# A change to a kernel

A Trainium2 kernel in raw Bass. Each change is traced through the code before it is run; then its result is given, and at the end why.

## The inputs

From the reference program:

~~~python
D_MODEL = 1024
BATCH = 1
SEQ = 256
DEPTH = 2
N_META = 16
HEAD_DIM = 64
N_Q_HEADS = 8
N_KV_HEADS = 2
GROUP = N_Q_HEADS // N_KV_HEADS
ATTN_WIDTH = N_Q_HEADS * HEAD_DIM
KV_WIDTH = N_KV_HEADS * HEAD_DIM
WINDOW = 128
BLOCK = 128
CONV_CH = D_MODEL // 2
CONV_WIDTH = 31
N_BUCKETS = 32
MAX_DISTANCE = 128
D_FF = 2816
N_EXPERTS = 8
TOP_K = 2
D_EXPERT = 1408
N_DENSE = (DEPTH + 1) // 2
N_MOE = DEPTH // 2
ALPHA = (2 * DEPTH) ** 0.25
BETA = (8 * DEPTH) ** -0.25
LN_EPS = 1e-5
Q_END = ATTN_WIDTH
K_END = Q_END + KV_WIDTH
V_END = K_END + KV_WIDTH
GLU_END = V_END + 2 * CONV_CH
GA_END = GLU_END + D_MODEL
GC_END = GA_END + D_MODEL
IN_WIDTH = GC_END
GRID_W = 64
CTX_LEN = 256
N_MIXERS = 2
N_HEADS = 16
HEAD_DIM_2 = D_MODEL // N_HEADS
NA_KH = 8
NA_KW = 16
NA_QCB = NA_KW
NA_KCB = 2 * NA_KW
WA_KV_HEADS = 4
WA_GROUPS = N_HEADS // WA_KV_HEADS
WA_WINDOW = 128
WA_BLOCK = 128
FFN_RES = 0.5
ROPE_BASE = 10000.0
N_MOD = 9
ALPHA_2 = (2 * DEPTH) ** 0.25
NEG_INF = -1e30
def setup_inputs(seed=0):
    out = dict(first_inputs(seed))
    for name, value in second_inputs(seed + 1).items():
        if name != "x":
            out[name + "_2"] = value
    return out
def setup_inputs(seed=0):
    import zlib
    import numpy as np
    out = dict(_drawn_inputs(seed))
    spreads = {}
    factors = {'conv_b': 4.659,
     'conv_ln_g': 14.112,
     'conv_ln_b': 26.286,
     'sinks': 23.664,
     'ctx_2': 121.39,
     'b_mod_2': 7.934,
     'na_rpb_2': 64.0,
     'wa_sinks_2': 143.894,
     'rel_bias': 2.817,
     'c_ctx_2': 3.21}
    for name, (base, spread) in spreads.items():
        noise = np.random.default_rng([zlib.crc32(name.encode()), seed]).standard_normal(out[name].shape)
        drawn = base * np.exp(spread * noise) if base else spread * noise
        out[name] = __import__('jax').numpy.asarray(drawn.astype(out[name].dtype))
    for name, factor in factors.items():
        out[name] = (out[name] * factor).astype(out[name].dtype)
    return out
~~~

## The kernel

This version passes the check below. Parts that the changes do not touch are left out, as marked.

~~~python
import math
from contextlib import ExitStack, nullcontext
import numpy as np
import concourse.bass as bass
import concourse.mybir as mybir
F32 = mybir.dt.float32
F32R = mybir.dt.float32r
U32 = mybir.dt.uint32
ACT = mybir.ActivationFunctionType
ALU = mybir.AluOpType
AX_X = mybir.AxisListType.X
P = 128
# ... lines 13 to 21 left out
HD = 64
# ... lines 23 to 31 left out
ROPE = [8, 9, 0, 1, 2, 3, 4, 5, 6, 7]
# ... lines 33 to 42 left out
U_ROW, U_AT = 320, 48
# ... lines 44 to 57 left out
MOD_LAYER = MOD_STEPS // 2
# ... lines 59 to 65 left out
C_ID, C_PERM, C_COS, C_SIN = 0, 128, 256, 512
# ... lines 67 to 208 left out
        self.name, self.half, self.source, self.host, self.first = name, half, ph[source], ph[host], first
# ... lines 210 to 231 left out
    last = {n: ph[n].n - KH - KC for n in ("fa0", "fb0", "fa1")}
# ... lines 233 to 237 left out
class Tally:
    def __init__(self, sem):
        self.sem, self.n, self.off = sem, 0, 0
    def inc(self, ins, by=1):
        self.n += by
        ins.then_inc(self.sem, by)
        return ins
    @property
    def value(self):
        return self.n + self.off
def build(nc, ins, out):
# ... lines 249 to 256 left out
    with ctx:
        def sb(name, shape, dt=F32, where=None):
            return (where or ctx).enter_context(nc.sbuf_tensor(name, shape, dt))
        def sem(name):
            return ctx.enter_context(nc.semaphore(name))
# ... lines 262 to 265 left out
        UHF = sb("UH", [P, U_AT + KC * T2], F32R)
        ULF = sb("UL", [P, U_AT + KC * T2], F32R)
        UH1, UL1 = [t[:, U_AT:U_AT + KC * U_ROW].rearrange("p (k t) -> p k t", k=KC) for t in (UHF, ULF)]
        UH2, UL2 = [t[:, U_AT:U_AT + KC * T2].rearrange("p (k t) -> p k t", k=KC) for t in (UHF, ULF)]
# ... lines 270 to 272 left out
        CST = sb("CST", [P, C_END])
# ... lines 274 to 287 left out
        DEN = sb("DEN", [P, 8])
        ESK = sb("ESK", [P, 8])
        RDEN = sb("RDEN", [P, 8])
# ... lines 291 to 295 left out
        FREE = sb("FREE", [P, 16])
        AB = sb("AB", [P, 5, 2, 2, KC])
        GA = sb("GA", [P, 5, 2 * KC])
        with ExitStack() as region:
            HIDH = sb("HIDH", [P, KH, T2], F32R, region)
            HIDL = sb("HIDL", [P, KH, T2], F32R, region)
            SILHT = sb("SILHT", [P, 4, T2], where=region)
            CB = sb("CB", [P, N_EXP, SEQ], where=region)
            MROW = sb("MROW", [P, 2, 256], where=region)
            MRAW = sb("MRAW", [P, W_STEP], where=region)
# ... lines 306 to 313 left out
        SEL = HIDLF[:, 2 * D_EXP:4 * D_EXP].rearrange("p (t c) -> p t c", t=2)
        XV = [t[:, 0:KC * T2].rearrange("p (k a c) -> p k a c", k=KC, a=2) for t in (UHF, ULF)]
        YS = CB[:, :, :].rearrange("p e t -> p (e t)").rearrange("p (b d) -> p b d", b=2)
        YG = [MRAW[:, :].rearrange("p (t d) -> p t d", t=2), YS]
        with ExitStack() as region:
# ... lines 319 to 325 stand in the diff
            CONV = sb("CONV", [P, KCV, L1], where=region)
            KZ = sb("KZ", [P, 2, L1], where=region)
            VZ = sb("VZ", [P, 2, 3 * P], where=region)
            SB1 = sb("SB1", [P, 4, L1], where=region)
            PT1 = sb("PT1", [P, 2, 3 * P + NMETA], where=region)
            AO = sb("AO", [P, 4, L1], where=region)
            OHT = sb("OHT", [NBUCK + 1, 2 * BW], where=region)
            BROW = sb("BROW", [8, 2 * BW], where=region)
            RB = sb("RB", [NBUCK + 1, 8], where=region)
            with ExitStack() as sub:
                Q1 = sb("Q1", [P, 5, L1], where=sub)
                B1 = [sb(f"B1_{q}", [P, 8, n], where=sub) for q, n in enumerate((NMETA, NMETA + P, L1))]
# ... lines 338 to 340 left out
        PSA = ctx.enter_context(nc.psum_tensor("PS", [P, 8, 512], F32))
        PS = [PSA[:, b, :] for b in range(8)]
# ... lines 343 to 348 left out
        IDENT = CST[:, C_ID:C_ID + P]
# ... lines 350 to 380 left out
        s_dve = sem("s_dve")
        s_sc = sem("s_sc")
        s_sb = sem("s_sb")
        s_ex = sem("s_ex")
        s_tp = sem("s_tp")
        s_pt = sem("s_pt")
# ... lines 387 to 393 stand in the diff
        s_vt = sem("s_vt")
        s_vs = sem("s_vs")
        s_nbd = [sem(f"s_nbd{h}") for h in range(2)]
        s_nb = sem("s_nb")
        s_rpb = sem("s_rpb")
# ... lines 399 to 432 left out
        s_rope = sem("s_rope")
# ... lines 434 to 474 left out
        atts = {}
        unit = kvn = its = 0
        for name, nq, groups, inner, values in (
# ... lines 478 to 490 left out
            else:
# ... lines 492 to 500 left out
                a.uh, a.ul = UH2, UL2
            a.sink = name != "na"
# ... lines 503 to 520 left out
        def slot_piece(p, t):
            x = PIECES * GATES_FROM + t + PIECE_SLOTS - 1
            return (p, *divmod(x, PIECES)) if x < p.pieces else (p.next, *divmod(x - p.pieces, PIECES))
        def multiplied(eng, p, s):
            eng.wait_ge(s_pc, p.piece(s, PIECES - 1) + 1)
        def seen_by(a, qt):
            k0, nk = a.keys[qt]
            return k0, nk, [j for j, (c, n) in enumerate(a.vt) if c >= k0 and c + n <= k0 + nk]
        def slot_units(a, t):
            it, r = divmod(t, 4)
            half, r = divmod(r, 2)
            own = ([1, 0] if r == 0 else [2]) if len(a.qts) == 3 else [r]
            units = []
            for x, qt in enumerate(own):
                k0, nk = a.keys[qt]
                at = (0, 0) if x == 0 else (SEQ, 3 * P)
                tiles = [j for j, (c, n) in enumerate(a.vt) if c + n <= nk]
                units.append((2 * (t % 4) + x, it, half, qt, nk, tiles) + at)
# ... lines 539 to 546 stand in the diff
        KEPT = SMALL[0][:, 0:32].rearrange("p (t r e) -> p t r e", t=2, r=2)
        CHOSEN = SMALL[0][:, 32:48].rearrange("p (t e) -> p t e", t=2)
        PLACE = SMALL[0][:, 48:64].rearrange("p (t e) -> p t e", t=2)
        BEYOND = SMALL[0][:, 64:80].rearrange("p (t e) -> p t e", t=2)
        OVER, NTH = SMALL[0][:, 80:88], SMALL[0][:, 88:96]
        PRIOR = SMALL[0][:, 96:160].rearrange("p (e f) -> p e f", e=8)
# ... lines 553 to 575 left out
        def streams_of(r):
            return [(st, t0, nt) for st, (t0, nt) in enumerate(STREAM) if r[0] <= t0 < r[0] + r[1]]
        def mod_steps(name):
            steps = [(s, t, k, r) for s, (t, _, k, r) in enumerate(ph[name].steps) if s >= MOD_FROM[name]]
# ... lines 580 to 613 left out
        def hid_made(p, s):
            _, e, _, r = p.steps[s]
# ... lines 616 to 620 left out
        def _(sp):
# ... lines 622 to 667 left out
            def bias_tiles(layer):
# ... lines 669 to 674 left out
                for q, (q0, nq) in enumerate(((0, NMETA), (NMETA, P), (NMETA + P, P))):
                    nk = q0 + nq
# ... lines 677 to 696 left out
            for i in range(DEPTH):
                in_steps(f"fa{i}", 2 + N_EXP + 4 * i)
                w, p = (ins["w_wa"], ph["waqkv"]) if i else (ins["w_na"], ph["naqkv"])
                for s, (_, _, k, _) in enumerate(p.steps):
# ... lines 701 to 703 left out
                else:
                    for s, (_, _, k, _) in enumerate(ph["wo0"].steps[:RAW_SLOTS]):
                        load(ph["wo0"], s, ins["w_o"][0][k])
                if i == 0:
                    a = atts["na"]
                    sp.wait_ge(s_nas, 16 * 64)
                    sp.wait_ge(s_ul, KC * (U_IDX["naqkv.1"] + 1))
                    for it in range(a.inner):
                        if it >= 2:
                            sp.wait_ge(s_sb, a.unit0 + len(a.qts) * (it - 2) + 2)
                        sp.dma_start(window_bias_of(it), na_bias[it].rearrange("r q a h k -> (r q) a (h k)"))\
                            .then_inc(s_nbd[it % 2], 16)
                if i == 0:
                    for s, (_, _, k, _) in enumerate(ph["wo0"].steps):
# ... lines 718 to 726 left out
        def _(pool):
            pool.memset(ONES[:, :], 1.0 / D).then_inc(s_ms, 1)
            pool.memset(ONESC[:, :], 1.0 / CONVC).then_inc(s_ms, 1)
            pool.memset(EPST[:, 0:1], EPS).then_inc(s_ms, 1)
            pool.memset(FREE[:, 0:1], 0.0).then_inc(s_mpc, 2)
# ... lines 732 to 738 stand in the diff
                for qr in range(4):
                    for h in range(16):
                        src = bass.AP(tensor=rpb_rows.tensor,
                                      offset=h * RPB_R * RPB_C + (7 - qr) * RPB_C + 15,
                                      ap=[[RPB_LEN - 1, 64], [RPB_C, 4], [1, 64]])
                        dst = na_bias[h // 2, qr % 2, :, qr // 2, h % 2, :].rearrange("q (r k) -> q r k", r=4)
                        pool.dma_start(dst, src).then_inc(s_nas, 16)
            def bias_row_copies(layer):
                if layer == 0:
# ... lines 748 to 750 left out
                    pool.dma_start(bias_rows, bias_row.to_broadcast([8, P, 2 * BW])).then_inc(s_browd, 16)
            for i in range(DEPTH):
# ... lines 753 to 756 left out
                for half in range(2):
                    other = 1 - half
                    pool.memset(KZ[other * HD:other * HD + HD, half, :], 0.0).then_inc(s_zero, 1)
                    pool.wait_ge(s_zero, 4 * i + 2 * half + 1)
                    pool.memset(VZ[:, half, :].rearrange("p (j d) -> p j d", d=P)[:, :, other * HD:other * HD + HD], 0.0)\
# ... lines 762 to 765 left out
            def modulate(name, ln, layer, idx, n):
                for c in range(KC):
# ... lines 768 to 770 left out
                    for st, (t0, nt) in enumerate(STREAM):
                        if t0 < NMETA + n:
                            last = pool.tensor_scalar(TMP[:, c % 4, t0 - NMETA:t0 - NMETA + nt], H[:, c, t0:t0 + nt],
                                                      mod(layer, idx + 1, c, st), mod(layer, idx, c, st), ALU.mult, ALU.add)
                    last.then_inc(s_um, 1)
            def tables(layer):
# ... lines 777 to 785 left out
                for hn in named:
# ... lines 787 to 790 left out
                    pool.tensor_scalar(GA[:, hn.table, :], vec(hn.gcol, 2 * KC), ALPHA, None, ALU.mult).then_inc(s_tab, 1)
# ... lines 792 to 812 left out
            def half_residual(hn):
                pool.wait_ge(s_rstd, hn.q + 1)
                for c in range(KC):
                    x = H[:, c, hn.c0:hn.c0 + SEQ]
                    pool.wait_ge(s_hva, hn.base(c + 1))
                    pool.tensor_tensor(x, x, RSTD[:, hn.t], ALU.mult).then_inc(s_hz, 1)
                    pool.wait_ge(s_hz, hn.base(c + 1))
                    pool.tensor_scalar(x, x, GA[:, hn.table, c:c + 1], GA[:, hn.table, KC + c:KC + c + 1],
                                       ALU.mult, ALU.add).then_inc(s_hnew, 1)
# ... lines 822 to 830 left out
            for c in range(KC):
                if c >= 4:
                    pool.wait_ge(s_ul, KC * U_IDX["fa0"] + c - 3)
                pool.tensor_scalar(TMP[:, c % 4, 0:CTX], H[:, c, L1:TALL], mod(0, 1, c, 1), mod(0, 0, c, 1),
                                   ALU.mult, ALU.add).then_inc(s_um, 1)
# ... lines 836 to 843 left out
            for c in range(KC):
                x = H[:, c, L1:TALL]
                pool.tensor_scalar(x, x, ALPHA, None, ALU.mult).then_inc(s_hnew, 1)
# ... lines 847 to 862 left out
        def _(pe):
# ... lines 864 to 967 left out
            def hidden_turn(x):
# ... lines 969 to 971 left out
                pe.transpose(PS[4 + 2 * (x % 2)][:, 0:P], VHB[:, x % 2, :], IDENT).then_inc(s_ht, 1)
# ... lines 973 to 1043 left out
            def turned_pairs(r0, r1):
                for r in range(r0, r1):
                    pe.wait_ge(s_eva, ph["waqkv"].evacs("a", ROPE[r] // 2 + 1))
                    if r >= 2:
                        pe.wait_ge(s_rope, r - 1 if r < ROPE_EARLY else r)
# ... lines 1049 to 1106 left out
            def first_attention(i):
                a, p = atts[f"b{i}"], ph[f"win{i}"]
                def values():
# ... lines 1110 to 1115 left out
                def scores(t):
                    if t >= 2:
                        pe.wait_ge(s_ex, a.unit0 + t - 1)
# ... lines 1119 to 1123 left out
                def turn(t):
                    if t == 0:
                        pe.wait_ge(s_vs, a.kv0 + 1)
                    else:
                        pe.wait_ge(s_pt, a.unit0 + t)
                    pe.wait_ge(s_o, a.unit0 + t + 1)
                    for _, it, half, qt, nk, tiles, at, to in slot_units(a, t):
                        nq = a.qts[qt][1]
                        for x, j in enumerate(tiles):
                            c, nt = a.vt[j]
                            last = pe.transpose(PS[6][0:nt, to + x * P:to + x * P + nq], SB1[0:nq, t % 4, at + c:at + c + nt],
                                                IDENT[0:nq, 0:nq])
                    last.then_inc(s_tp, 1)
                def times_values(t):
# ... lines 1138 to 1140 left out
                    pe.wait_ge(s_pt, a.unit0 + t + 1)
                    units = slot_units(a, t)
                    for y, (_, _, half, qt, _, tiles, _, to) in enumerate(units):
                        q0, nq = a.qts[qt]
                        for x, j in enumerate(tiles):
                            nt = a.vt[j][1]
                            last = pe.matmul(PS[7][:, q0:q0 + nq], VZ[0:nt, half, j * P:(j + 1) * P],
                                             PT1[0:nt, t % 2, to + x * P:to + x * P + nq],
                                             start=t % 4 == 0 and x == y == 0,
                                             stop=t % 4 == 3 and y == len(units) - 1 and x == len(tiles) - 1)
                    last.then_inc(s_pv, 1)
                def slot(t):
                    if t == 0:
                        values()
# ... lines 1155 to 1161 left out
            def attention(name):
                a = atts[name]
                n = len(a.qts)
                def value(v):
                    if v < 2:
# ... lines 1167 to 1173 stand in the diff
                def scores(g):
                    it, qt = divmod(g, n)
                    k0, nk, _ = seen_by(a, qt)
                    if g >= 2:
                        pe.wait_ge(s_ex, a.unit0 + g - 1)
                    if name == "wa" and qt == 0 and it >= 4:
                        pe.wait_ge(s_rope, ROPE_EARLY + it - 3)
                    for half in range(2):
                        r = slice(HD * half, HD * half + HD)
                        last = pe.matmul(PS[2 * (g % 2) + half][:, 0:nk], QKV[r, it, qt * P:(qt + 1) * P],
                                         QKV[r, a.key0 + a.chunk(it), k0:k0 + nk], start=True, stop=True)
# ... lines 1185 to 1191 stand in the diff
                        pe.wait_ge(s_vs, a.kv0 + 2)
                    for half in range(2):
                        for x, j in enumerate(tiles):
                            c = a.vt[j][0] - k0
                            last = pe.transpose(PS[4 + half][:, x * P:(x + 1) * P], SB2[:, 2 * (g % 2) + half, c:c + P], IDENT)
                    last.then_inc(s_tp, 1)
                def times_values(g):
                    it, qt = divmod(g, n)
# ... lines 1200 to 1223 stand in the diff
                scores(1)
                for g in range(a.total + 2):
                    if g + 2 < a.total:
                        scores(g + 2)
                    if g < a.total:
                        turn(g)
                    if 1 <= g <= a.total:
                        times_values(g - 1)
                    if name == "wa" and ROPE_EARLY + g < len(ROPE):
                        turned_pairs(ROPE_EARLY + g, ROPE_EARLY + g + 1)
# ... lines 1234 to 1242 stand in the diff
            pe.matmul(PS[6][0:8, 0:BW], RB[:, :], OHT[:, 0:BW], start=True, stop=True).then_inc(s_brow, 1)
            pe.matmul(PS[7][0:8, 0:BW], RB[:, :], OHT[:, BW:2 * BW], start=True, stop=True).then_inc(s_brow, 1)
            for i in range(DEPTH):
                c0, n = (0, L1) if i == 0 else (NMETA, SEQ)
                slot = first_attention(i)
# ... lines 1248 to 1257 left out
                for s in range(p.n):
                    if s >= 2:
                        pe.wait_ge(s_evd, p.evacs("d", s - 1))
                    for b in range(2):
# ... lines 1262 to 1264 left out
                        there = (s_mixl, (KCV + KC) * i) if b else (s_atl, atts[f"b{i}"].it0)
# ... lines 1266 to 1279 left out
            attention("na")
            pe.wait_ge(s_atl, atts["na"].it0 + 8)
# ... lines 1282 to 1286 left out
            pe.wait_ge(s_rope, 6)
            attention("wa")
            pe.wait_ge(s_atl, atts["wa"].it0 + 8)
# ... lines 1290 to 1294 left out
        def _(act):
# ... lines 1296 to 1301 left out
            for l in range(2):
                act.dma_start(SK1[:, l, :], ins["sinks"][l:l + 1, :].to_broadcast([P, 8])).then_inc(s_const, 16)
            act.dma_start(SK2[:, :], ins["sinks_2"].to_broadcast([P, 16])).then_inc(s_const, 16)
            def high(p, s, h):
                if h == 0:
                    act.wait_ge(s_raw[p.raw(s)], p.loads(s) * 16)
                raw, wh, _ = piece_views(p, s, h)
                if p.piece(s, h) >= PIECE_SLOTS:
                    act.wait_ge(s_pc, p.piece_user(s, h))
                act.activation(wh, raw, ACT.Copy).then_inc(s_hi, 1)
# ... lines 1312 to 1341 left out
            def plain_u(name, c0, n, ln):
                def make(c):
                    act.wait_ge(s_ln, LN_BASE[ln] + c + 1)
                    act.activation(UH1[:, c, c0:c0 + n], H[:, c, c0:c0 + n], ACT.Copy).then_inc(s_uh, 1)
                return 1, make
            def modulated_u(name, c0, n):
                def make(c):
                    act.wait_ge(s_um, UM_IDX[name] * KC + c + 1)
                    act.activation(UH2[:, c, 0:n], TMP[:, c % 4, 0:n], ACT.Copy).then_inc(s_uh, 1)
# ... lines 1351 to 1354 left out
            def mod_out(k):
                act.wait_ge(s_mpc, k + 3)
                act.wait_ge(s_mr[k % 2], (k // 2) * 64 + 16)
                act.activation(MROW[:, k % 2, :], mod_bank(k)[:, 0:256], ACT.Copy).then_inc(s_mev, 1)
# ... lines 1359 to 1372 left out
            def context_input(x):
                for c in context_chunks(x):
                    act.wait_ge(s_um, UM_IDX["fa0"] * KC + c + 1)
                    act.activation(UH2[:, c, SEQ:T2], TMP[:, c % 4, 0:CTX], ACT.Copy).then_inc(s_uh, 1)
            def routed():
                for b in range(4):
                    act.wait_ge(s_htt, b + 1)
                    act.activation(HTH[:, b // 2, 512 * (b % 2):512 * (b % 2) + 512], PS[TOKEN_BANKS[b]][:, :], ACT.Copy).then_inc(s_hth, 1)
# ... lines 1381 to 1384 left out
            def gathered(q, k):
                n = pair_slots(q)
                act.wait_ge(s_xg, KC * q + k + 1)
                act.activation(XV[q % 2][:, k, :, 0:n], PS[1 + 2 * (k % 2)][:, :].rearrange("p (a c) -> p a c", a=2)[:, :, 0:n],
                               ACT.Copy).then_inc(s_xev, 1)
            def hidden(x):
                act.wait_ge(s_ht, x + 1)
                act.activation(VHH[:, x % KH, :], PS[4 + 2 * (x % 2)][:, 0:P], ACT.Copy).then_inc(s_hid, 1)
            def rows_out(v, b):
# ... lines 1394 to 1396 left out
                act.activation(YS[:, v % 2, cols], PS[5 + 2 * b][:, :], ACT.Copy).then_inc(s_yev, 1)
# ... lines 1398 to 1425 left out
            def combined():
                act.wait_ge(s_yg, 64)
                for t in range(2):
                    act.activation(YG[0][:, t, :], YG[0][:, t, :], ACT.Copy, scale=GT[:, t, 2:3]).then_inc(s_ygs, 1)
# ... lines 1430 to 1446 left out
            def in_steps(name, copies=None):
                p = ph[name]
                for s, (t, _, k, (c0, n)) in enumerate(p.steps):
                    if copies:
# ... lines 1451 to 1454 left out
                        act.activation(dsts[1], pair_banks(p, s)[1], ACT.Copy, scale=scale).then_inc(s_eva, 1)
                        ahead(p, s, (1,))
                    elif t == "u" and name != "wo0":
# ... lines 1458 to 1465 left out
                        act.activation(HIDH[:, k, hid_cols((c0, n))], HT[:, k % 2, 0:n], ACT.Copy).then_inc(s_hid, 1)
# ... lines 1467 to 1481 left out
            def copy_step(p, s, dsts, n, scale=1.0):
# ... lines 1483 to 1485 left out
                act.activation(dsts[1], PS[p.bank(s) + 1][:, 0:n], ACT.Copy, scale=scale).then_inc(s_eva, 1)
                ahead(p, s, (1,))
            def first_attention(i):
                a = atts[f"b{i}"]
                def values():
                    act.wait_ge(s_vt, a.kv0 + 1)
# ... lines 1492 to 1496 left out
                    last.then_inc(s_vs, 1)
                def exps(t):
                    act.wait_ge(s_sb, a.unit0 + t + 1)
# ... lines 1500 to 1505 left out
                    last.then_inc(s_ex, 1)
                def divided(t):
# ... lines 1508 to 1512 left out
                    last.then_inc(s_o, 1)
                def copy_turned(t):
                    act.wait_ge(s_tp, a.unit0 + t + 1)
                    for _, _, _, qt, _, tiles, _, to in slot_units(a, t):
                        nq = a.qts[qt][1]
                        last = act.activation(PT1[0:NMETA, t % 2, to:to + nq], PS[6][0:NMETA, to:to + nq], ACT.Copy)
                        if len(tiles) > 1:
                            last = act.activation(PT1[:, t % 2, P:len(tiles) * P], PS[6][:, P:len(tiles) * P], ACT.Copy)
                    last.then_inc(s_pt, 1)
                def slot(t):
                    if t == 0:
                        values()
# ... lines 1525 to 1530 left out
                    if t >= 6 and t % 4 == 2:
                        it = (t - 6) // 4
                        act.wait_ge(s_pv, a.unit0 + 4 * (it + 1))
                        act.activation(AO[:, it, a.lo:a.hi], PS[7][:, a.lo:a.hi], ACT.Copy).then_inc(s_ao, 1)
                return slot
            def attention(name):
                a = atts[name]
                n = len(a.qts)
                def exps(g):
                    it, qt = divmod(g, n)
                    _, nk, _ = seen_by(a, qt)
                    act.wait_ge(s_sb, a.unit0 + g + 1)
                    for half in range(2):
                        b = 2 * (g % 2) + half
                        last = act.activation(SB2[:, b, 0:nk], PS[b][:, 0:nk], ACT.Exp, bias=NM[:, b:b + 1],
                                              accum_out=DEN[:, b:b + 1])
# ... lines 1547 to 1549 left out
                    last.then_inc(s_ex, 1)
                def copy_turned(g):
                    _, nk, _ = seen_by(a, g % n)
                    act.wait_ge(s_tp, a.unit0 + g + 1)
                    if g >= 2:
                        act.wait_ge(s_pv, a.unit0 + g - 1)
                    act.activation(PT2[:, 2 * (g % 2):2 * (g % 2) + 2, 0:nk], PSA[:, 4:6, 0:nk], ACT.Copy).then_inc(s_pt, 1)
                def value(v):
# ... lines 1558 to 1565 stand in the diff
                for g in range(a.total + 3):
                    if 1 <= g <= a.total:
                        copy_turned(g - 1)
                    if g + 1 < a.total:
                        exps(g + 1)
                    for v in range(2, a.values):
# ... lines 1572 to 1578 stand in the diff
                    high(ph["win0"], s, h)
            act.wait_ge(s_vec, 16)
            norm("emb", H, H, V_EMB, 0, L1, u=plain_u("win0", 0, L1, "emb"))
            act.wait_ge(s_brow, 2)
            act.activation(BROW[:, 0:BW], PS[6][0:8, 0:BW], ACT.Copy).then_inc(s_brow, 1)
            act.activation(BROW[:, BW:2 * BW], PS[7][0:8, 0:BW], ACT.Copy).then_inc(s_brow, 1)
            act.wait_ge(s_const, 16 * 6)
            act.activation(SCF[:, :, :], CC[:, :, :], ACT.Silu).then_inc(s_silc, 1)
            for i in range(DEPTH):
# ... lines 1588 to 1600 left out
                for half in range(2):
                    r = slice(half * HD, half * HD + HD)
                    act.activation(KZ[r, half, :], PS[p.bank(6)][r, 0:L1], ACT.Copy)
                act.activation(Q1[:, 4, :], PS[p.bank(6) + 1][:, 0:L1], ACT.Copy).then_inc(s_eva, 1)
                ahead(p, 6, (1,))
                slot = first_attention(i)
                def gates_out(s):
                    multiplied(act, p, s)
                    for j in range(2):
                        last = act.activation(SG[:, 2 * (s - GATES_FROM) + j, :], PS[p.bank(s) + j][:, 0:L1], ACT.Copy)
# ... lines 1611 to 1613 left out
                def rounded_out(it0, it1):
                    for it in range(it0, it1):
                        act.wait_ge(s_ao, 4 * i + it + 1)
                        act.activation(UH1[:, it, c0:c0 + n], AO[:, it, c0:c0 + n], ACT.Copy).then_inc(s_ath, 1)
# ... lines 1618 to 1632 left out
                def conv_high(c):
                    act.wait_ge(s_ln, LN_BASE[f"cv{i}"] + c + 1)
                    act.activation(UH1[:, 4 + c, c0:c0 + n], CONV[:, c, c0:c0 + n], ACT.Copy).then_inc(s_mixh, 1)
# ... lines 1636 to 1641 left out
                for s in range(4):
                    ahead(p, s)
                    for m in range(2):
                        act.wait_ge(s_mix, KC * i + 2 * s + m + 1)
                        act.activation(MIXH[:, 2 * s + m, c0:c0 + n], TMP[:, 2 + m, 0:n], ACT.Copy).then_inc(s_mixh, 1)
# ... lines 1647 to 1673 left out
        def _(dve):
            own = Tally(s_dve)
            def link(ins):
                own.inc(ins)
                dve.wait_ge(s_dve, own.value)
# ... lines 1679 to 1686 left out
            def norm(name, src, c0, n, u=None, between=None, beside=None):
# ... lines 1688 to 1698 left out
                for c in range(cs + lag):
                    if c < cs:
                        x = src[:, c, c0:c0 + n]
                        dve.tensor_tensor(x, x, RSTD[:, 0:n], ALU.mult).then_inc(s_nrm, 1)
# ... lines 1703 to 1715 left out
            def mod_sum(layer):
                dve.wait_ge(s_mrt, layer + 1)
                tiles = slice(layer * MOD_LAYER, (layer + 1) * MOD_LAYER)
# ... lines 1719 to 1819 left out
            def visits():
                p = ph["moe"]
                routed()
                for s, (t, v, k, _) in enumerate(p.steps):
                    if t == "u":
# ... lines 1825 to 1830 left out
                        dve.tensor_tensor(VHB[:, x % 2, :], VSIL[:, x % 2, :], PS[p.bank(s)][:, P:2 * P], ALU.mult).then_inc(s_evd, 1)
# ... lines 1832 to 1843 left out
            def combined_sum():
                for t in range(2):
                    dve.wait_ge(s_ygs, t + 1)
                    dve.wait_ge(s_yg, 64)
                    dve.scalar_tensor_tensor(YG[0][:, t, :], YG[1][:, t, :], GT[:, t, 3:4], YG[0][:, t, :],
                                             ALU.mult, ALU.add).then_inc(s_ysum, 1)
            def combined(x):
                for b in range(2):
                    dve.wait_ge(s_yt, 2 * x + b + 1)
                    h = H[:, 4 * x + 2 * b:4 * x + 2 * b + 2, NMETA:NMETA + SEQ]
                    dve.scalar_tensor_tensor(h, h, ALPHA, PS[1 + 2 * b][:, :].rearrange("p (c t) -> p c t", c=2),
                                             ALU.mult, ALU.add).then_inc(s_comb, 1)
            def half_norm(hn, j):
# ... lines 1857 to 1863 left out
                if j == hn.rstd:
                    dve.wait_ge(s_hstd, hn.q + 1)
                    dve.reciprocal(RSTD[:, hn.t], STD[:, hn.t]).then_inc(s_rstd, 1)
                    dve.wait_ge(s_rstd, hn.q + 1)
                v, v1, u, u1 = hn.make.get(j, (0, 0, 0, 0))
                while v < v1 or u < u1:
                    if v < v1 and v < u + 2:
                        if v >= 2:
                            dve.wait_ge(s_ul, hn.u + v - 1)
                        dve.scalar_tensor_tensor(TMP[:, 2 + v % 2, hn.t], H[:, v, cols], AB[:, hn.table, hn.half, 0, v:v + 1],
                                                 RSTD[:, hn.t], ALU.mult, ALU.mult).then_inc(s_hva, 1)
                        v += 1
                    else:
                        dve.wait_ge(s_uh, hn.u + u + 1)
                        dve.scalar_tensor_tensor(UL2[:, u, hn.t], TMP[:, 2 + u % 2, hn.t], AB[:, hn.table, hn.half, 1, u:u + 1],
                                                 UH2[:, u, hn.t].bitcast(F32), ALU.add, ALU.subtract).then_inc(s_ul, 1)
# ... lines 1880 to 1885 left out
            def in_steps(name, gate=None, residuals=None):
                p = ph[name]
                for s, (t, e, k, (c0, n)) in enumerate(p.steps):
# ... lines 1889 to 1892 left out
                    if t == "u" and name != "wo0":
                        x = up_number(p, s)
                        dve.wait_ge(s_sil, SIL_BASE[name] + x + 1)
                        dve.tensor_tensor(HT[:, k % 2, 0:n], SIL[:, k % 2, 0:n], pair_banks(p, s)[1],
                                          ALU.mult).then_inc(s_evd, 1)
# ... lines 1898 to 1930 left out
            def first_attention(i):
                a = atts[f"b{i}"]
                def normalised(t):
                    dve.wait_ge(s_ex, a.unit0 + t + 1)
                    units = [(u[0], a.qts[u[3]][1], u[4], u[6]) for u in slot_units(a, t)]
                    for b, nq, _, _ in units:
                        own.inc(dve.tensor_tensor(DEN[0:nq, b:b + 1], DEN[0:nq, b:b + 1], ESK[0:nq, b:b + 1], ALU.add))
                    dve.wait_ge(s_dve, own.value)
                    for b, nq, _, _ in units:
                        last = dve.reciprocal(RDEN[0:nq, b:b + 1], DEN[0:nq, b:b + 1])
                    last.then_inc(s_rd, 1)
                def biased(t):
                    dve.wait_ge(s_sc, a.unit0 + t + 1)
                    units = slot_units(a, t)
                    for _, it, half, qt, nk, _, at, _ in units:
                        nq = a.qts[qt][1]
                        ps = PS[4 + t % 2][0:nq, at:at + nk]
                        own.inc(dve.tensor_tensor(ps, ps, B1[qt + 3 - len(a.qts)][0:nq, 2 * it + half, 0:nk], ALU.add))
                    dve.wait_ge(s_dve, own.value)
                    for b, _, _, qt, nk, _, at, _ in units:
                        nq = a.qts[qt][1]
                        own.inc(dve.tensor_reduce(NMX[0:nq, b:b + 1], PS[4 + t % 2][0:nq, at:at + nk], AX_X, ALU.max, negate=True))
                    dve.wait_ge(s_dve, own.value)
                    for b, it, half, qt, _, _, _, _ in units:
# ... lines 1955 to 1959 left out
            def rotated(r0, r1):
                for r in range(r0, r1):
                    dve.wait_ge(s_rsw, r + 1)
                    x, t = QKV[:, ROPE[r], 0:SEQ], TMP[:, r % 2, 0:SEQ]
                    own.inc(dve.tensor_tensor(t, turned_bank(r), CST[:, C_SIN:C_SIN + SEQ], ALU.mult))
                    link(dve.tensor_tensor(x, x, CST[:, C_COS:C_COS + SEQ], ALU.mult))
                    dve.tensor_tensor(x, x, t, ALU.add).then_inc(s_rope, 1)
# ... lines 1967 to 1973 stand in the diff
                    b = 2 * (g % 2)
                    dve.wait_ge(s_sc, a.unit0 + g + 1)
                    both = PSA[:, b:b + 2, 0:nk]
                    if nk == T2:
                        if name == "na":
# ... lines 1979 to 1981 left out
                        else:
                            bias = CST[:, C_WAM + SEQ * qt:C_WAM + SEQ * (qt + 1)].rearrange("p (h k) -> p h k", h=1)\
                                .to_broadcast([P, 2, SEQ])
                        near = PSA[:, b:b + 2, 0:SEQ]
                        link(dve.tensor_tensor(near, near, bias, ALU.add))
                    if a.sink:
                        link(dve.tensor_reduce(NMX[:, b:b + 2], both, AX_X, ALU.max, negate=True))
                        link(dve.tensor_tensor(NM[:, b:b + 2], NMX[:, b:b + 2], NSK2[:, 2 * it:2 * it + 2], ALU.min))
                        dve.tensor_tensor(ESK[:, b:b + 2], NM[:, b:b + 2], SK2[:, 2 * it:2 * it + 2], ALU.add).then_inc(s_sb, 1)
                    else:
                        dve.tensor_reduce(NM[:, b:b + 2], both, AX_X, ALU.max, negate=True).then_inc(s_sb, 1)
                def inverted(g):
                    b = 2 * (g % 2)
                    dve.wait_ge(s_ex, a.unit0 + g + 1)
# ... lines 1996 to 2018 stand in the diff
                for g in range(a.total + 3):
                    if g < a.total:
# ... lines 2021 to 2033 stand in the diff
                        x = HPAD[:, c, c0 + w:c0 + w + n]
                        y = CONV[:, c, c0:c0 + n]
                        tap = vec(V_DW + (layer * KCV + c) * TAPS + w)
                        if w == 0:
                            own.inc(dve.tensor_scalar(y, x, tap, vec(V_CB + 4 * layer + c), ALU.mult, ALU.add))
                        elif w < TAPS - 1:
                            dve.wait_ge(s_dve, own.value - KCV + 1)
                            own.inc(dve.scalar_tensor_tensor(y, x, tap, y, ALU.mult, ALU.add))
                        else:
                            dve.wait_ge(s_dve, own.value - KCV + 1 + c)
                            dve.scalar_tensor_tensor(y, x, tap, y, ALU.mult, ALU.add).then_inc(s_cv, 1)
# ... lines 2045 to 2049 left out
            own.inc(dve.tensor_scalar(NSK1[:, :, :], SK1[:, :, :], -1.0, None, ALU.mult))
            link(dve.tensor_scalar(NSK2[:, :], SK2[:, :], -1.0, None, ALU.mult))
            for i in range(DEPTH):
# ... lines 2053 to 2055 left out
                for s in range(4):
# ... lines 2057 to 2059 left out
                    dve.tensor_tensor(HPAD[:, s, TAPS - 1:TAPS - 1 + L1], PS[p.bank(s)][:, 0:L1],
                                      TMP[:, s % 2, 0:L1], ALU.mult).then_inc(s_evd, 1)
# ... lines 2062 to 2069 left out
                for t in range(SLOTS):
                    s, h = divmod(PIECES * GATES_FROM + t, PIECES)
# ... lines 2072 to 2077 left out
                def rests_out(it0, it1):
                    for it in range(it0, it1):
                        dve.wait_ge(s_ath, 4 * i + it + 1)
                        dve.tensor_tensor(UL1[:, it, c0:c0 + n], AO[:, it, c0:c0 + n], UH1[:, it, c0:c0 + n].bitcast(F32),
                                          ALU.subtract).then_inc(s_atl, 1)
# ... lines 2083 to 2235 left out
def kernel(**inputs):
# ... lines 2237 to 2240 left out
    ins = {k: nc.dram_tensor(f"in_{k}", a.shape, F32, kind="ExternalInput").ap() for k, a in arrays.items()}
# ... lines 2242 to 2246 left out
~~~

## The check

Each version is built for the chip and then run in the instruction-level simulator with its race detector on. The run must end, and the outputs must be finite and agree with the reference within bounds. A version can fail by a data race, a semaphore race, a deadlock, NaN or inf, wrong values, a read of memory that it has not written, or a refusal by the build. The simulator fills memory that was never written with NaN and refuses most reads of bytes that still belong to an earlier tile.

## Change 1, to the kernel above

~~~diff
--- before.py
+++ after.py
@@ -319,7 +319,6 @@
             QKV = sb("QKV", [P, 24, T2], where=region)
             SB2 = sb("SB2", [P, 4, T2], where=region)
             PT2 = sb("PT2", [P, 4, T2], where=region)
-            OS2 = sb("OS2", [P, 2, 4, P], where=region)
         with ExitStack() as region:
             SG = sb("SG", [P, 16, L1], where=region)
             HPAD = sb("HPAD", [P, KCV, TAPS - 1 + L1], where=region)
@@ -387,7 +386,7 @@
         s_pv = sem("s_pv")
         s_o = sem("s_o")
         s_rd = sem("s_rd")
-        s_ot = sem("s_ot")
+        s_wn = sem("s_wn")
         s_ath = sem("s_ath")
         s_atl = sem("s_atl")
         s_zero = sem("s_zero")
@@ -539,8 +538,10 @@
             return units
         def value_at(a, v):
             return len(a.qts) * (v - 2) + 3
-        def out_at(a, it):
+        def out_after(a, it):
             return len(a.qts) * (it + 1) + 1
+        def weights_at(a, g):
+            return g + 1 + sum(x.total for x in (atts["na"], atts["wa"]) if x.unit0 < a.unit0)
         def turned_bank(r):
             return PS[1 + 2 * (r % 2)][:, 0:SEQ] if r < ROPE_EARLY else PS[7][:, SEQ:T2]
         TOKEN_BANKS = [0, 2, 6, 7]
@@ -732,7 +733,6 @@
             pool.memset(FREE[:, 1:2], 0.0).then_inc(s_mev, 2)
             pool.memset(FREE[:, 2:3], 0.0).then_inc(s_mr[0], 16)
             pool.memset(FREE[:, 3:4], 0.0).then_inc(s_mr[1], 16)
-            pool.memset(FREE[:, 4:5], 0.0).then_inc(s_ot, 8)
             def window_bias():
                 pool.dma_start(rpb_rows, ins["na_rpb"].to_broadcast([64, RPB_LEN])).then_inc(s_rpb, 16)
                 pool.wait_ge(s_rpb, 16)
@@ -1167,7 +1167,7 @@
                         bank = PS[4 + v]
                     else:
                         bank = PS[7]
-                        pe.wait_ge(s_atl, a.it0 + v - 2)
+                        pe.wait_ge(s_vs, a.kv0 + v)
                     for j, (c, nt) in enumerate(a.vt):
                         last = pe.transpose(bank[:, j * P:(j + 1) * P], a.vsrc[v][:, c:c + nt], IDENT)
                     last.then_inc(s_vt, 1)
@@ -1185,7 +1185,7 @@
                     last.then_inc(s_sc, 1)
                 def turn(g):
                     k0, nk, tiles = seen_by(a, g % n)
-                    pe.wait_ge(s_ex, a.unit0 + g + 1)
+                    pe.wait_ge(s_wn, weights_at(a, g))
                     if g:
                         pe.wait_ge(s_pt, a.unit0 + g)
                     else:
@@ -1200,24 +1200,16 @@
                     _, _, tiles = seen_by(a, qt)
                     pe.wait_ge(s_pt, a.unit0 + g + 1)
                     pe.wait_ge(s_vs, a.kv0 + a.chunk(it) + 1)
-                    if g:
-                        pe.wait_ge(s_o, a.unit0 + g)
-                    for half in range(2):
-                        out = PS[6][:, HD * half:HD * half + HD]
-                        for x, j in enumerate(tiles):
-                            last = pe.matmul(out, PT2[:, 2 * (g % 2) + half, x * P:(x + 1) * P],
+                    if qt == 0 and it:
+                        pe.wait_ge(s_atl, a.it0 + it)
+                    for x, j in enumerate(tiles):
+                        for half in range(2):
+                            r = slice(HD * half, HD * half + HD)
+                            last = pe.matmul(PS[6][r, qt * P:(qt + 1) * P],
                                              QKV[:, a.value0 + a.chunk(it), j * P + HD * half:j * P + HD * half + HD],
+                                             PT2[:, 2 * (g % 2) + half, x * P:(x + 1) * P],
                                              start=(x == 0), stop=(x == len(tiles) - 1))
                     last.then_inc(s_pv, 1)
-                def out_turned(it):
-                    pe.wait_ge(s_o, a.unit0 + n * (it + 1))
-                    pe.wait_ge(s_atl, a.it0 + it)
-                    pe.wait_ge(s_vs, a.kv0 + min(it + 3, a.values))
-                    if name == "wa":
-                        pe.wait_ge(s_rope, len(ROPE))
-                    for qt in range(n):
-                        last = pe.transpose(PS[7][:, qt * P:(qt + 1) * P], OS2[:, it % 2, qt, :], IDENT)
-                    last.then_inc(s_ot, 1)
                 scores(0)
                 value(0)
                 value(1)
@@ -1234,9 +1226,6 @@
                     for v in range(2, a.values):
                         if g == value_at(a, v):
                             value(v)
-                    for it in range(a.total // n):
-                        if g == out_at(a, it):
-                            out_turned(it)
             pe.wait_ge(s_ms, 3)
             norm("emb", H, ONES, 0, L1, s_x, lambda c: 16)
             pe.wait_ge(s_btab, 16 * 3)
@@ -1558,8 +1547,8 @@
                     act.wait_ge(s_vt, a.kv0 + v + 1)
                     act.activation(a.vsrc[v], PS[4 + v if v < 2 else 7], ACT.Copy).then_inc(s_vs, 1)
                 def rounded_out(it):
-                    act.wait_ge(s_ot, a.it0 + it + 1)
-                    act.activation(UH2[:, it, 0:n * P], PS[7][:, 0:n * P], ACT.Copy).then_inc(s_ath, 1)
+                    act.wait_ge(s_pv, a.unit0 + n * (it + 1))
+                    act.activation(UH2[:, it, 0:n * P], PS[6][:, 0:n * P], ACT.Copy).then_inc(s_ath, 1)
                 value(0)
                 value(1)
                 exps(0)
@@ -1572,7 +1561,7 @@
                         if g == value_at(a, v) + 1:
                             value(v)
                     for it in range(a.total // n):
-                        if g == out_at(a, it) + 1:
+                        if g == out_after(a, it):
                             rounded_out(it)
             for s in range(AHEAD):
                 for h in range(PIECES):
@@ -1967,7 +1956,6 @@
             def attention(name):
                 a = atts[name]
                 n = len(a.qts)
-                inverse = {}
                 def biased(g):
                     it, qt = divmod(g, n)
                     _, nk, _ = seen_by(a, qt)
@@ -1996,23 +1984,16 @@
                     if a.sink:
                         link(dve.tensor_tensor(DEN[:, b:b + 2], DEN[:, b:b + 2], ESK[:, b:b + 2], ALU.add))
                     if g >= 2:
-                        dve.wait_ge(s_o, a.unit0 + g - 1)
-                    own.inc(dve.reciprocal(RDEN[:, b:b + 2], DEN[:, b:b + 2]))
-                    inverse[g] = own.value
-                def scaled(g):
-                    it, qt = divmod(g, n)
-                    b = 2 * (g % 2)
-                    dve.wait_ge(s_dve, inverse[g])
-                    dve.wait_ge(s_pv, a.unit0 + g + 1)
-                    if qt == 0 and it >= 2:
-                        dve.wait_ge(s_ot, a.it0 + it - 1)
-                    dve.tensor_tensor(OS2[:, it % 2, qt, :].rearrange("p (h d) -> p h d", h=2),
-                                      PS[6][:, 0:P].rearrange("p (h d) -> p h d", h=2),
-                                      RDEN[:, b:b + 2].rearrange("p (h d) -> p h d", d=1).to_broadcast([P, 2, HD]),
-                                      ALU.mult).then_inc(s_o, 1)
+                        dve.wait_ge(s_wn, weights_at(a, g - 2))
+                    link(dve.reciprocal(RDEN[:, b:b + 2], DEN[:, b:b + 2]))
+                    _, nk, _ = seen_by(a, g % n)
+                    for half in range(2):
+                        w = SB2[:, b + half, 0:nk]
+                        last = dve.tensor_scalar(w, w, RDEN[:, b + half:b + half + 1], None, ALU.mult)
+                    last.then_inc(s_wn, 1)
                 def rest_out(it):
                     dve.wait_ge(s_ath, a.it0 + it + 1)
-                    dve.tensor_tensor(UL2[:, it, 0:n * P], PS[7][:, 0:n * P], UH2[:, it, 0:n * P].bitcast(F32),
+                    dve.tensor_tensor(UL2[:, it, 0:n * P], PS[6][:, 0:n * P], UH2[:, it, 0:n * P].bitcast(F32),
                                       ALU.subtract).then_inc(s_atl, 1)
                 biased(0)
                 biased(1)
@@ -2021,13 +2002,11 @@
                         inverted(g)
                     if g + 2 < a.total:
                         biased(g + 2)
-                    if 1 <= g <= a.total:
-                        scaled(g - 1)
+                    for it in range(a.total // n):
+                        if g == out_after(a, it):
+                            rest_out(it)
                     if name == "wa" and ROPE_EARLY + g < len(ROPE):
                         rotated(ROPE_EARLY + g, ROPE_EARLY + g + 1)
-                    for it in range(a.total // n):
-                        if g == out_at(a, it) + 1:
-                            rest_out(it)
             def conv(layer, c0, n, lo, hi):
                 for w in range(lo, hi):
                     for c in range(KCV):
~~~

### Trace

**Step 1. The diff in order.**
1. `OS2` goes; it was the last buffer of the region holding `QKV`, `SB2` and `PT2`.
2. Semaphore `s_ot` goes, `s_wn` comes.
3. `out_at` becomes `out_after` (same formula); `weights_at` is new.
4. The Pool memset of `FREE[:, 4:5]` that added 8 to `s_ot` goes.
5. PE `value`: the guard of bank 7 changes from `s_atl` to `s_vs`.
6. PE `turn`: `s_ex` becomes `s_wn`.
7. PE `times_values`: operands swapped, output in `PS[6][r, qt*P...]`, `s_atl` guard; `out_turned` and its call go.
8. ACT `rounded_out`: waits on `s_pv`, reads bank 6, runs one trip earlier.
9. DVE: `scaled` goes, `inverted` scales `SB2` in place, `rest_out` reads bank 6 one trip earlier and before `rotated`.

**Step 2. Layout.** Nothing followed `OS2` in its region, so `QKV`, `SB2` and `PT2` keep their offsets and space shrinks. `FREE[:, 4:5]` has no printed reader. The memset's sole purpose was the offset of `s_ot`, and every printed use of `s_ot` goes.

**Step 3. Does losing the `s_o` increments starve a wait?** `scaled` incremented `s_o` once per unit. The first attention waits `pe.wait_ge(s_o, a.unit0 + t + 1)`. If `na` were counted before `b1`, that wait would hang. The PE stream runs both trips of `for i in range(DEPTH)` with `first_attention(i)`, and only then `attention("na")` and `attention("wa")`. The old Pool preset of 8 on `s_ot` equals the four iterations of each of `b0` and `b1`, so the bases count `b0`, `b1`, `na`, `wa`. The waits of `b0` and `b1` need only ACT's `last.then_inc(s_o, 1)`. Both later waits on `s_o` are gone as well, so nothing starves.

**Step 4. Values of `s_wn`.** It is incremented once per unit, by DVE only. `na` has four query tiles and 8 iterations, so total = 32; `wa` has two, so total = 16. For `na`, `weights_at(a, g)` = g+1: 1 to 32. For `wa` the sum adds 32: 33 to 48. `inverted(g)` waits for unit g-2, which is already issued on the same queue, so it can be met.

**Step 5. In-place scaling on DVE.** `dve.wait_ge(s_ex, a.unit0 + g + 1)` orders the ACT writes of `SB2` and `DEN`. `link(dve.reciprocal(...))` waits for completion before `RDEN` is used as a pointer scalar. This matters because the Trainium skill's VectorE page says a pointer scalar can be read stale without a semaphore. Each `tensor_scalar` has one SBUF tensor input, fp32, and exactly the same range for input and output, so there is no partial overlap. The two halves are disjoint, and the increment sits on the second on a strict FIFO queue. `SB2[:, b + half, 0:nk]` covers what `exps` wrote and what `turn` reads, `c = a.vt[j][0] - k0`, inside nk.

**Step 6. Can ACT overwrite `SB2` or `DEN` too early?** `exps(g+2)` runs in ACT trip g+1 after `copy_turned(g)`, which waits `s_tp` at unit0+g+1. Those transposes waited for `s_wn` of unit g. So reciprocal, scaling and transposes are all complete. `RDEN` of unit g-2 is covered by the explicit `s_wn` wait. `biased(g+2)` writes `ESK` after the DEN add of unit g was linked.

**Step 7. The new matmul.** Stationary: `QKV[keys, j*P + 64*half ...]`, K=128, M=64. Moving: `PT2[keys, 128 queries]`. Result: [64 dims, 128 queries] on partitions 0:64 or 64:128. That is what the old product plus transpose of `OS2` gave: row `half*64+d`, column query. Output start partitions 0 and 64 are legal column tiles, both operands start at partition 0, and output is 128 columns of one bank.

Do the interleaved groups break each other? Half 0 opens at x=0, then half 1 opens at x=0, then both accumulate. The Trainium skill's PSUM page limits the clearing by a first matmul to the bank and the quadrants written: half 0 touches quadrants 0-1, half 1 touches 2-3. The bits of half 0 survive. The start of qt=1 clears bits of columns 0:128 of qt=0, but that group has finished and data is not cleared. All n*P columns are written before being read.

**Step 8. Bank 6 hand-over.** it=0: g=0 to g=n-1 write columns 0:128 up to (n-1)*128:n*128. ACT waits `s_pv` ≥ unit0+n, copies, increments `s_ath`. DVE waits `s_ath`, reads bank 6 as its only PSUM input, increments `s_atl`. PE at g=n has `qt == 0 and it` and waits `s_atl` ≥ it0+1. A middle case, g=4n, waits it0+4. ACT and DVE never read together, and PE writes in neither window. `UH2` is rewritten one trip earlier, but after `s_pv`; matmuls complete in program order, so earlier projection reads by PE are done.

**Step 9. Bank 7.** In `na`, v=2 first uses bank 7; the old wait was it0+0, equally no fence within the attention. v=3 waits `s_vs` ≥ kv0+3, i.e. value 2 copied out. v=7 waits kv0+7. Outputs no longer use bank 7, so the `s_atl` guard has nothing left to protect. In `wa`, four KV heads of 64 make two chunks, both in banks 4 and 5; bank 7 holds only turned pairs, guarded by `s_rope` ≥ r.

**Step 10. Cycle around trip 3?** PE trip 3: `scores(5)` needs exps(3), from ACT trip 2; `turn(3)` needs inverted(3) and copy_turned(2); `times_values(2)` needs rest_out(0). DVE trip 3 in `wa`: inverted(3), biased(5) needing only `scores(5)`, then rest_out(0). ACT trip 3 in `wa`: copy_turned(2), exps(4), then rounded_out(0), needing times_values(1) from PE trip 2. No cycle.

In `wa` trip 3, `turned_pairs(9, 10)` follows `times_values(2)`. DVE must do rest_out(0) before `rotated(9, 10)`, which waits for that turn. The diff places the `rest_out` loop before `rotated`, and that closes it.

**Step 11. Value timing and the tail.** Value 2: PE trip 3, ACT trip 4; its first reader, g=8, is in PE trip 9. Value 7: PE trip 23, ACT trip 24; reader g=28 in PE trip 29. Last output: times_values(a.total - 1) in PE trip a.total, `out_after(7)` = a.total + 1, inside the ACT and DVE loops that reach a.total + 2. PE then waits `s_atl` ≥ it0+8, which arrives.

**Step 12. First trip of `wa`.** times_values(0) has no `s_atl` wait, but PE already waited for `na`'s it0+8. The chain `s_wn` to `s_tp` to `s_pt` also puts DVE and ACT past their earlier queue work. `RDEN` reads of `na` are ordered back to DVE through `s_pv` and `s_ath`.

**Step 13. Numerics.** Dividing before the product instead of after is the same sum up to fp32 rounding. The denominators are positive sums of exponentials.

**Step 14. Weighing.** No fault was found. The riskiest access is PE's first write of the next iteration into `PS[6]` while ACT or DVE may still read it; `pe.wait_ge(s_atl, a.it0 + it)` closes it, with `rest_out` standing before `rotated` to avoid a cycle. Remaining doubt lies in omitted users of the removed names and in how the builder handles output at partition 64. The forecast is a pass.

Verdict before the run: it passes the check (chance of passing: 88 in 100).

### Result

The version passed the check. It also gave the right result on a Trainium2 chip.

## Why change 1 passed

A near version deadlocked:

~~~text
DeadlockException: Deadlock detected!
simulate(): machine quiescent with 46 timeline(s) still parked — deadlock:
  core 0 I-1489: parked on SemWait { wait: SyncWait { sync_type: semaphore, id: 109, ant_name: Some("s_lo"), wait_mode: sem_ge_imm, wait_value: Some(1016), wait_reg: None }, receive_overhead_ns: 0 }
  core 0 I-2379: parked on SemWait { wait: SyncWait { sync_type: semaphore, id: 135, ant_name: Some("s_ln"), wait_mode: sem_ge_imm, wait_value: Some(41), wait_reg: None }, receive_overhead_ns: 35 }
[cut]
~~~

From that version to this one:

~~~diff
--- before.py
+++ after.py
@@ -2003,9 +2003,9 @@
                     if g + 2 < a.total:
                         biased(g + 2)
-                    if name == "wa" and ROPE_EARLY + g < len(ROPE):
-                        rotated(ROPE_EARLY + g, ROPE_EARLY + g + 1)
                     for it in range(a.total // n):
                         if g == out_after(a, it):
                             rest_out(it)
+                    if name == "wa" and ROPE_EARLY + g < len(ROPE):
+                        rotated(ROPE_EARLY + g, ROPE_EARLY + g + 1)
             def conv(layer, c0, n, lo, hi):
                 for w in range(lo, hi):
~~~

The weakest place is trip 3 of `attention("wa")`, where bank 6 and the last rotation meet. `times_values(2)` has it = 1, qt = 0, so PE waits `s_atl` ≥ it0 + 1, which only DVE's `rest_out(0)` gives. PE issues `turned_pairs(9, 10)` after that wait, and `rotated(9, 10)` waits `s_rsw` ≥ 10 for it. `out_after(a, 0)` = 3 puts `rest_out(0)` in the same trip. The passing order, the `rest_out` loop before `rotated`, lets DVE free bank 6 first.

The near version differs only in that order. There DVE waits in `rotated(9, 10)` for a PE turn that sits behind `s_atl`, and `rest_out(0)` sits behind DVE's wait: a cycle. The cut message shows waits on `s_lo` ≥ 1016 and `s_ln` ≥ 41 among 46 parked timelines. It does not show this pair, so those two waits are likely downstream. The one differing hunk and the code fix the cause. The rule comes from the code: each engine's stream stops at its wait. `ROPE_EARLY` is left out; 6 follows from `pe.wait_ge(s_rope, 6)` just before `attention("wa")`.

The bank 6 hand-over itself is closed by `s_pv`, `s_ath` and `s_atl`. The swapped matmuls keep their halves in different quadrants, and the Trainium skill's PSUM page limits clearing to the quadrants written.

The trace in hindsight. Step 10 decided it: it found the exact trip-3 cycle that the near version ran into and the order that avoids it. One count in Step 3 is false: it speaks of both later waits on `s_o`, but the diff removes three, in PE `times_values`, in PE `out_turned` and in DVE `inverted`. Its conclusion that nothing starves stands. Steps 9 and 10 rest on values not printed: the number of `wa` value chunks, and `ROPE_EARLY` = 6 behind `turned_pairs(9, 10)`. Step 3 infers the unit bases from the old preset of 8, which matches four iterations each for `b0` and `b1`. The results, in the simulator and on the chip, settle Step 14's doubts about omitted users of removed names and about output at partition 64.

To carry over. When a hand-over wait such as `s_atl` is moved ahead of other work on one engine, compare the order of the matching work on the other engine within the same trip, here `rest_out` against `rotated`.
